# A change to a kernel

A Trainium2 kernel in raw Bass. Each change is traced through the code before it is run; then its result is given, and at the end why.

## The inputs

From the reference program:

~~~python
D_MODEL = 1024
BATCH = 1
SEQ = 512
DEPTH = 1
CHUNK = 64
POOL_GROUPS = 4
POOL_WINDOWS = (2, 4, 8, 16)
POOL_WIDTH = D_MODEL // 2
POOL_GROUP_DIM = POOL_WIDTH // POOL_GROUPS
SB_HEAD_DIM = 64
SB_HEADS = D_MODEL // 128
SB_WIDTH = SB_HEADS * SB_HEAD_DIM
SB_BLOCK = 128
MEM_LEN = 256
X_HEADS = 4
X_HEAD_DIM = D_MODEL // 16
X_WIDTH = X_HEADS * X_HEAD_DIM
N_BRANCHES = 3
D_FF = -(-8 * D_MODEL // (3 * 256)) * 256
RMS_EPS = 1e-6
IN_WIDTH = POOL_WIDTH + 3 * SB_WIDTH + X_WIDTH + N_BRANCHES * D_MODEL
DEPTH_2 = 2
N_MIXERS = 2
N_HGRN_LAYERS = (DEPTH_2 + 1) // 2
N_MLA_LAYERS = DEPTH_2 // 2
HGRN_EXPAND = 128
HGRN_HEADS = D_MODEL // HGRN_EXPAND
HGRN_VDIM = D_MODEL // HGRN_HEADS
HGRN_CHUNK = 64
MLA_HEADS = D_MODEL // 128
MLA_NOPE = 128
MLA_ROPE = 64
MLA_QK_HEAD = MLA_NOPE + MLA_ROPE
MLA_V_HEAD = 128
MLA_Q_LORA = D_MODEL // 4
MLA_KV_LORA = D_MODEL // 4
ROPE_THETA = 10000.0
Q_BLOCK = 128
D_FF_2 = 2816
FFN_CONV = 3
_drawn_inputs = setup_inputs
def setup_inputs(seed=0):
    out = dict(first_inputs(seed))
    for name, value in second_inputs(seed + 1).items():
        if name != "x":
            out[name + "_2"] = value
    return out
def setup_inputs(seed=0):
    import zlib
    import numpy as np
    out = dict(_drawn_inputs(seed))
    spreads = {}
    factors = {'pool_scale': 3.601,
     'norm_mem': 8.0,
     'norm_mix_post': 3.002,
     'norm_ffn_pre': 2.834,
     'norm_ffn_post': 4.221,
     'norm_mix_2': 5.392,
     'norm_ffn_2': 4.335,
     'hgrn_out_norm_2': 7.423,
     'mla_q_a_norm_2': 8.0,
     'mla_kv_a_norm_2': 8.0,
     'mla_q_norm_2': 8.0,
     'mla_k_norm_2': 8.0,
     'ffn_conv_b_2': 8.0}
    for name, (base, spread) in spreads.items():
        noise = np.random.default_rng([zlib.crc32(name.encode()), seed]).standard_normal(out[name].shape)
        drawn = base * np.exp(spread * noise) if base else spread * noise
        out[name] = __import__('jax').numpy.asarray(drawn.astype(out[name].dtype))
    for name, factor in factors.items():
        out[name] = (out[name] * factor).astype(out[name].dtype)
    return out
~~~

## The kernel

This version passes the check below. Parts that the changes do not touch are left out, as marked.

~~~python
from contextlib import ExitStack
import numpy as np
import concourse.bass as bass
from concourse import mybir
P = 128
S = 512
D = 1024
KD = D // P
M = 256
FF = 2816
NFF = FF // P
GROUPS = (12, NFF - 12)
# ... lines 13 to 15 left out
TILE = S
# ... lines 17 to 35 left out
_COLS = (
    ("g_mix_pre", 8), ("g_mem", 8), ("eps", 1), ("ones", 128), ("ident", 128), ("pool_scale", 4), ("g_mix_post", 8), ("g_ffn_pre", 8), ("g_ffn_post", 8),
# ... lines 38 to 52 left out
    def mark(self, *event):
        self.n += 1
        assert self.table.setdefault(event, self.n) == self.n, event
        return self.sem, 1
    def at(self, *event):
        return self.sem, self.table[event] if self.counted else 0
class NoInstruction:
    def then_inc(self, sem, by):
        return self
# ... lines 62 to 71 left out
    def wait_ge(self, sem, value):
        if self.real and self.met.get(id(sem), 0) < value:
            self.met[id(sem)] = value
            self.op.wait_ge(sem, value)
# ... lines 76 to 79 left out
class Memory:
    def __init__(self, nc, ctx):
# ... lines 82 to 93 left out
        self.ss = sb("sum_of_squares", TILE)
# ... lines 95 to 100 left out
        self.T = Signal(sem("s_tensor_done"))
        self.A = Signal(sem("s_scalar_done"))
        self.V = Signal(sem("s_vector_done"))
# ... lines 104 to 117 left out
    def col(self, name, k=0, n=1):
        c = COL[name] + k
        return self.par[:, c:c + n]
# ... lines 121 to 130 left out
    def sq_tile(self, k, width=TILE):
        return self.sq[:, k * TILE:k * TILE + width]
# ... lines 133 to 152 left out
def unit_of(m, *event):
    return m.U.table[event] - 1
def high_to(m, s, u):
    while s.unit <= min(u, m.n_units - 1):
        high(m, s)
# ... lines 158 to 162 left out
def products(m, t, out, base, pairs, start=True, stop=True):
    for n, (blk, xh, xl) in enumerate(pairs):
        c = base + blk * P
        t.op.matmul(out, m.wh[:, c:c + P], xh, start=start and n == 0, stop=False, skip_group_check=True)
        t.op.matmul(out, m.wl[:, c:c + P], xh, start=False, stop=False, skip_group_check=True)
        ins = t.op.matmul(out, m.wh[:, c:c + P], xl, start=False, stop=stop and n == len(pairs) - 1,
                          skip_group_check=True)
# ... lines 170 to 187 left out
def tokens(ap, half):
    return ap[:, half[0] * HALF:(half[0] + 1) * HALF] if half else ap
def pe_wide(m, t, kb, events, xh, xl, bank=None, half=()):
    bank = bank or m.gb
    sl = slice(kb * TILE, (kb + 1) * TILE)
    for b in range(WIDE):
        base = take_unit(m, t, b)
        ins = products(m, t, tokens(bank(b), half), base, [(kb, tokens(xh[:, sl], half), tokens(xl[:, sl], half))],
# ... lines 196 to 200 left out
def pe_sum_over_partitions(m, t, event, out, src):
    t.op.matmul(out, m.col("ones", 0, P), src, start=True, stop=True).then_inc(*m.T.mark(*event))
# ... lines 203 to 206 left out
def pe_split_sum(m, t, event, out, ones, parts):
    for n, x in enumerate(parts):
        ins = t.op.matmul(out, ones, x, start=n == 0, stop=n == 1, skip_group_check=True)
# ... lines 210 to 213 left out
def act_square(m, s, stage, j, src, width=TILE):
    if j == 0:
        s.op.activation(m.ss[:, 0:width], src, ACT.Square).then_inc(*m.A.mark(stage, "square", j))
        return
    if j > 2:
        s.wait_ge(*m.V.at(stage, "sum", j - 2))
    s.op.activation(m.sq_tile(j % 2, width), src, ACT.Square).then_inc(*m.A.mark(stage, "square", j))
# ... lines 221 to 227 left out
def dve_square_sum(m, v, stage, j, width=TILE):
    if j == 0:
        return
    v.wait_ge(*m.A.at(stage, "square", j))
    if j > 1:
        v.wait_ge(*m.V.at(stage, "sum", j - 1))
    v.op.tensor_tensor(m.ss[:, 0:width], m.ss[:, 0:width], m.sq_tile(j % 2, width), ALU.add)\
        .then_inc(*m.V.mark(stage, "sum", j))
# ... lines 236 to 243 left out
    for kb, half in pieces(stage):
# ... lines 245 to 247 left out
        pe_wide(m, t, kb, events, m.nh, m.nl, half=half)
# ... lines 249 to 254 left out
def square_place(m, j):
    return (m.ss[:, :], m.sq_tile(1), m.sq_tile(0))[j] if j < 3 else m.big_tile(j)
def pe_total_of_squares(m, t, stage):
    for j in range(VECTOR_SUMS + 1, KD):
        t.wait_ge(*m.A.at(stage, "square", j))
        t.op.matmul(m.ab(3), m.col("ones", 0, P), square_place(m, j), start=j == VECTOR_SUMS + 1, stop=False,
                    skip_group_check=True)
    t.wait_ge(*m.V.at(stage, "sum", VECTOR_SUMS))
    t.op.matmul(m.ab(3), m.col("ones", 0, P), m.ss[:, :], start=False, stop=True, skip_group_check=True)\
        .then_inc(*m.T.mark(stage, "total"))
def pe_norm_total(m, t, stage):
    t.wait_ge(*m.V.at(stage, "sum", KD - 1))
    pe_sum_over_partitions(m, t, (stage, "total"), m.ab(3), m.ss[:, :])
def act_norm_start(m, s, stage, first):
    first = unit_of(m, *first)
    high_to(m, s, first + WIDE + (3 if stage == "ffn0" else 1))
    s.tables(LOGEXP)
    s.wait_ge(*m.T.at(stage, "total"))
    act_rstd(m, s, (stage, "rstd"), m.rstd[:, :], m.ab(3), D)
    if not stage.startswith("ffn"):
        high_to(m, s, first + 2 * WIDE - (stage == "hgrn"))
# ... lines 276 to 281 left out
def pe_keep_busy(m, t, bank, widths):
    for w in widths:
        t.op.matmul(bank[:, 0:w], m.col("ones", 0, P), m.col("levels", 0, w), start=True, stop=True)
# ... lines 285 to 315 left out
def pe_memory_total(m, t):
    t.wait_ge(*m.V.at("mem", "sum", KD - 1))
    pe_sum_over_partitions(m, t, ("mem", "total"), m.ab(2, M), m.sq_tile(0, M))
# ... lines 319 to 327 left out
def act_start(m, s):
# ... lines 329 to 333 left out
    def squares(stage):
        for j in range(KD):
            (src, _, _), _ = start_tile(m, stage, j)
            if stage == "in" and j == KD // 2:
                s.wait_ge(*m.V.at("mem", "sum", KD - 1))
            s.op.activation(start_square(m, stage, j), src, ACT.Square).then_inc(*m.A.mark(stage, "square", j))
    s.tables(LOGEXP)
    s.wait_ge(m.s_raw[0], 16)
    for half in range(2):
# ... lines 343 to 351 left out
    high_to(m, s, 4)
    highs("in", (0, 1))
    high_to(m, s, 6)
# ... lines 355 to 358 left out
    s.wait_ge(*m.T.at("mem", "total"))
    act_rstd(m, s, ("mem", "rstd"), m.rstd2[:, 0:M], m.ab(2, M), D)
def dve_start(m, v):
# ... lines 362 to 370 left out
    def sums(stage, out):
        for j in range(1, KD):
            v.wait_ge(*m.A.at(stage, "square", j))
            if j > 1:
                v.wait_ge(*m.V.at(stage, "sum", j - 1))
            v.op.tensor_tensor(out, out if j > 1 else start_square(m, stage, 0), start_square(m, stage, j), ALU.add)\
                .then_inc(*m.V.mark(stage, "sum", j))
# ... lines 378 to 390 left out
    sums("mem", m.sq_tile(0, M))
    lows("in", range(4, KD))
    sums("in", m.ss[:, :])
# ... lines 394 to 407 left out
def pool_tiles(m, g):
    p, a, b = (m.sq_tile(0), m.sq_tile(1), m.ss[:, :]) if g % 2 else (m.big_tile(16), m.big_tile(17), m.rstd2)
# ... lines 410 to 413 left out
def pe_pool(m, t, g):
    bank = pool_bank(g)
    *_, src, _ = pool_tiles(m, g)
    t.wait_ge(*m.V.at("pool", "mixed", g))
# ... lines 418 to 432 left out
def dve_pool(m, v, g, between):
# ... lines 434 to 438 left out
    elif g:
        v.wait_ge(*m.T.at("in", "total"))
# ... lines 441 to 443 left out
    for k in range(g + 1):
        w = 1 << k
        v.op.tensor_copy(dst[:, 0:w], src[:, 0:w])
        v.op.tensor_tensor(dst[:, w:S], src[:, w:S], src[:, 0:S - w], ALU.add).then_inc(*m.V.mark("pool", "sum", g, k))
        if k == 0:
            between()
        v.wait_ge(*m.V.at("pool", "sum", g, k))
# ... lines 451 to 454 left out
    v.op.scalar_tensor_tensor(out=src, in0=src, scalar=1.0 / (2 << g), in1=p, op0=ALU.mult, op1=ALU.subtract)\
        .then_inc(*m.V.mark("pool", "mixed", g))
# ... lines 457 to 459 left out
def pe_cross(m, t):
# ... lines 461 to 469 left out
    def scores(tb):
        if tb:
            t.wait_ge(*m.A.at("cross", "exp", tb - 1))
        for h in range(4):
            r, tile = 64 * (h % 2), h // 2
            ins = t.op.matmul(m.ab(h % 2, M, (h // 2) * M), xq[r:r + 64, tile * TILE + tb * P:tile * TILE + (tb + 1) * P],
                              keys[r:r + 64, tile * M:(tile + 1) * M], start=h < 2, stop=h >= 2, skip_group_check=True)
# ... lines 477 to 498 left out
    for j in range(2):
        for h in (2 * j, 2 * j + 1):
            k, r = (h % 2) * 2 + h // 2, 64 * (h % 2)
            for mb in range(2):
                ins = t.op.matmul(m.a_bank[r:r + 64, j * 512:(j + 1) * 512],
                                  vals[:, j * M + mb * P + r:j * M + mb * P + r + 64],
                                  pt[:, (2 * k + mb) * TILE:(2 * k + mb + 1) * TILE], start=mb == 0, stop=mb == 1,
                                  skip_group_check=True)
# ... lines 507 to 524 left out
def act_cross(m, s):
# ... lines 526 to 534 left out
    for tb in range(TB):
# ... lines 536 to 542 left out
        if tb:
            probs(tb - 1)
            high_to(m, s, unit_of(m, "pool", tb) + SLOTS)
            act_pool(m, s, tb - 1)
    probs(TB - 1)
    high_to(m, s, unit_of(m, "stick", "q", 0) + SLOTS)
# ... lines 549 to 553 left out
    for u in range(2):
        if u:
            high_to(m, s, unit_of(m, "stick", "k", 0) + SLOTS)
# ... lines 557 to 648 left out
def pe_stick_scores(m, t, i, hh):
# ... lines 650 to 660 left out
    for kb in (0, 1, 3, 2):
        out, sl = zb[:, ZOFF[kb]:ZOFF[kb] + S - kb * P], slice(kb * P, (kb + 1) * P)
        t.op.matmul(out, keys[:, sl], queries[:, kb * P:S], start=kb != 3, stop=False, skip_group_check=True)
        t.op.matmul(out, keys[:, sl], m.ql[:, kb * P:S], start=False, stop=False, skip_group_check=True)
    for kb in range(TB):
        ins = t.op.matmul(zb[:, ZOFF[kb]:ZOFF[kb] + P], ident, mask, start=False, stop=False, skip_group_check=True)
    ins.then_inc(*m.T.mark("stick", "scores", i, hh))
def pe_stick_suffix(m, t, i, hh):
# ... lines 669 to 671 left out
    for x in stick_split(m):
        for kb in range(TB):
            for j in range(kb, TB):
                o = ZOFF[kb] + (j - kb) * P
                ins = t.op.matmul(zb[:, o:o + S - j * P], neg_tri if j == kb else neg_ones, x[:, ZOFF[j]:ZOFF[j] + S - j * P],
                                  start=False, stop=False, skip_group_check=True)
    ins.then_inc(*m.T.mark("stick", "suffix", i, hh))
def pe_stick_values(m, t, i):
# ... lines 680 to 682 left out
    for kb in range(TB):
        for hh in range(2):
            r, x = 64 * hh, lg[hh]
            ins = t.op.matmul(m.a_bank[r:r + 64, 3 * 512 + kb * P:4 * 512], vtok[:, kb * P + r:kb * P + r + 64],
                              x[:, ZOFF[kb]:ZOFF[kb] + S - kb * P], start=kb == 0, stop=kb == 3, skip_group_check=True)
# ... lines 688 to 691 left out
    for half in range(2):
# ... lines 693 to 753 left out
def act_stick(m, s, i):
    vtok = stick_tiles(m)[3]
    keep = [m.rstd2, m.ss[:, :]]
    first = unit_of(m, "stick", "v", i) - 2
# ... lines 758 to 761 left out
    def gate2(half):
        s.wait_ge(*m.V.at("stick", "gate2", i, half))
        s.op.activation(m.sq_tile(half), m.sq_tile(half), ACT.Sigmoid).then_inc(*m.A.mark("stick", "gate2", i, half))
    high_to(m, s, first + (4 if i else 3))
# ... lines 766 to 769 left out
    high_to(m, s, first + 5)
# ... lines 771 to 774 left out
    high_to(m, s, first + 6)
# ... lines 776 to 780 left out
    high_to(m, s, first + 7)
    gate2(0)
    high_to(m, s, first + 8)
    act_stick_weights(m, s, i, 0)
    high_to(m, s, first + 9)
# ... lines 786 to 789 left out
    high_to(m, s, first + 10)
# ... lines 791 to 796 left out
def dve_stick(m, v, i):
# ... lines 798 to 800 left out
    keep = [m.rstd2, m.ss[:, :]]
# ... lines 802 to 811 left out
    def gate2(half):
        v.wait_ge(*m.U.at("stick", "gate2", i, half))
        dve_scaled(m, v, m.sq_tile(half), m.gb(1)).then_inc(*m.V.mark("stick", "gate2", i, half))
        v.wait_ge(*m.A.at("stick", "gate2", i, half))
        v.wait_ge(*m.A.at("cross", "kept", 7))
        v.op.tensor_tensor(y(half), y(half), m.sq_tile(half), ALU.mult).then_inc(*m.V.mark("stick", "gated", i, half))
# ... lines 818 to 860 left out
def act_merge(m, s):
    for j in range(0, KD, 2):
        for n in range(2):
            high(m, s)
            s.tables(SIGMOID)
            s.wait_ge(*m.V.at("merge", "gate", j + n))
            s.op.activation(m.sq_tile(n), m.sq_tile(n), ACT.Sigmoid).then_inc(*m.A.mark("merge", "gate", j + n))
            if j == 0 and n == 0:
                act_stick_out(m, s, 3)
        high(m, s)
        for n in range(2):
            s.wait_ge(*m.V.at("merged", "all", j + n))
            s.op.activation(m.high_tile(j + n), m.big_tile(j + n), ACT.Copy).then_inc(*m.A.mark("merge", "high", j + n))
def dve_merge(m, v):
    for j in range(0, KD, 2):
        for n in range(2):
            v.wait_ge(*m.U.at("merge", "gate", j + n))
            if j:
                v.wait_ge(*m.V.at("merged", "all", j - 2 + n))
            dve_scaled(m, v, m.sq_tile(n), m.gb(n)).then_inc(*m.V.mark("merge", "gate", j + n))
            if j == 0 and n == 0:
                dve_stick_low_out(m, v, 3)
        for n in range(2):
            y = m.big_tile(j + n)
            v.wait_ge(*(m.U if n else m.T).at("merge", "out", j + n))
            v.wait_ge(*m.A.at("merge", "gate", j + n))
            v.op.tensor_tensor(m.sq_tile(n), m.sq_tile(n), m.gb(2 + n), ALU.mult)\
                .then_inc(*m.V.mark("merge", "gated", j + n))
            v.wait_ge(*m.V.at("merge", "gated", j + n))
            v.wait_ge(*m.V.at("merged", j + n))
            v.op.tensor_tensor(y, y, m.sq_tile(n), ALU.add).then_inc(*m.V.mark("merged", "all", j + n))
            v.wait_ge(*m.A.at("merge", "high", j + n))
            v.op.tensor_tensor(m.high_tile(j + n + 8), y, m.high_tile(j + n).bitcast(F32), ALU.subtract)\
                .then_inc(*m.V.mark("merge", "low", j + n))
def mixed_bank(m, j):
    return m.ab(j) if j < WIDE else m.gb(j % 4)
def pe_project_mix(m, t):
    hi, lo = m.bigr[:, 0:8 * TILE], m.bigr[:, 8 * TILE:16 * TILE]
    for kb in range(KD):
        t.wait_ge(*m.V.at("merge", "low", kb))
        pe_wide(m, t, kb, [("mixed", j) for j in range(WIDE)], hi, lo, m.ab)
    for j in range(WIDE, KD - 1):
        t.wait_ge(*(m.V.at("merge", "gate", 2 + j) if 3 < j < 6 else m.V.at("merge", "gated", 7 if j == 3 else 6)))
        pe_tile(m, t, ("mixed", j), mixed_bank(m, j), hi, lo)
    base = take_unit(m, t)
    for half in range(2):
        t.wait_ge(*m.A.at("mixed", "kept", 0 if half else 3))
        for kb in range(KD):
# ... lines 909 to 918 stand in the diff
    if stage == "mixed":
        return tokens(m.ab(2) if half else m.ab(3), (half,))
    return tokens(m.gb(2) if half else m.gb(0), (half,))
# ... lines 922 to 927 stand in the diff
    s.op.activation(tokens(m.sq_tile(1), (half,)), src, ACT.Square).then_inc(*m.A.mark(stage, "square", KD - 1, half))
def act_half_rstd(m, s, stage, half):
    s.tables(LOGEXP)
    s.wait_ge(*m.T.at(stage, "total", half))
    act_rstd(m, s, (stage, "rstd", half), tokens(m.rstd2, (half,)), half_total(m, stage, half), D)
def dve_half_sum(m, v, stage, half):
    out = tokens(m.ss[:, :], (half,))
    v.wait_ge(*m.A.at(stage, "square", KD - 1, half))
    v.wait_ge(*m.V.at(stage, "sum", KD - 2))
    v.op.tensor_tensor(out, out, tokens(m.sq_tile(1), (half,)), ALU.add).then_inc(*m.V.mark(stage, "sum", KD - 1, half))
def act_project_mix(m, s):
    first = unit_of(m, "mixed", 0)
    s.tables(LOGEXP)
    high_to(m, s, first + WIDE)
    for j in range(KD - 1):
        f = m.big_tile(j)
        high_to(m, s, first + SLOTS + j)
        if j == 0:
            s.wait_ge(*m.V.at("merge", "low", 7))
        s.wait_ge(*m.U.at("mixed", j))
        s.op.activation(f, mixed_bank(m, j), ACT.Copy).then_inc(*m.A.mark("mixed", "kept", j))
        s.wait_ge(*m.A.at("mixed", "kept", j))
        act_square(m, s, "mixed", j, f)
    s.wait_ge(*m.T.at("mixed", KD - 1, 0))
    act_half_square(m, s, "mixed", 0, last_mixed(m, 0))
    act_half_rstd(m, s, "mixed", 0)
    s.wait_ge(*m.U.at("mixed", KD - 1))
    act_half_square(m, s, "mixed", 1, last_mixed(m, 1))
# ... lines 956 to 964 stand in the diff
    late = fourth_unit(m, stage)
    for n, (j, half) in enumerate(pieces(stage)):
        src, hi, _ = residual_tile(m, j)
        s.wait_ge(*m.V.at(stage, "residual", j, *half))
        s.op.activation(tokens(hi, half), tokens(src, half), ACT.Identity, scale=m.col(gain, j))\
            .then_inc(*m.A.mark(*piece_event(stage, "high", j, half)))
        if n == 0 and stage == "ffn0":
            act_half_rstd(m, s, before, 1)
        if stage == "hgrn" and j >= GPSIMD_LOWS:
            s.op.activation(scaled_tile(m, j), src, ACT.Identity, scale=m.col(gain, j))\
                .then_inc(*m.A.mark(stage, "scaled", j))
        if stage == "hgrn" and half != (0,):
            s.op.activation(square_place(m, j), src, ACT.Square).then_inc(*m.A.mark(stage, "square", j))
        elif half != (0,) and j < 3:
            act_square(m, s, stage, j, src)
        if j == (4 if stage == "ffn0" else 2):
            high_to(m, s, late)
    if stage == "ffn0":
        for j in range(3, KD):
            act_square(m, s, stage, j, residual_tile(m, j)[0])
def dve_branch(m, v, before, stage, j, half, post_gain):
    h, f = tokens(residual_tile(m, j)[0], half), tokens(branch_tile(m, stage, j), half)
    for n in half or (0, 1):
        v.wait_ge(*m.A.at(before, "rstd", n))
    v.op.scalar_tensor_tensor(out=f, in0=f, scalar=m.col(post_gain, j), in1=tokens(m.rstd2, half), op0=ALU.mult,
                              op1=ALU.mult).then_inc(*m.V.mark(stage, "branch", j, *half))
    v.wait_ge(*m.V.at(stage, "branch", j, *half))
    v.op.tensor_tensor(h, h, f, ALU.add).then_inc(*m.V.mark(stage, "residual", j, *half))
def dve_last_branch(m, v, post_gain):
    j, h, f = KD - 1, residual_tile(m, KD - 1)[0], m.big_tile(KD - 1)
    for half in ((0,), (1,)):
        v.op.scalar_tensor_tensor(out=tokens(f, half), in0=last_mixed(m, *half), scalar=m.col(post_gain, j),
                                  in1=tokens(m.rstd2, half), op0=ALU.mult, op1=ALU.mult)\
            .then_inc(*m.V.mark("ffn0", "branch", j, *half))
    v.wait_ge(*m.V.at("ffn0", "branch", j, 1))
    v.op.tensor_tensor(h, h, f, ALU.add).then_inc(*m.V.mark("ffn0", "residual", j))
def dve_post_norm(m, v, before, stage, post_gain, gain):
    todo = pieces(stage)
    def low(j, half):
        if stage == "hgrn" and j >= GPSIMD_LOWS:
            return
        src, hi, lo = (tokens(x, half) for x in residual_tile(m, j))
        v.wait_ge(*m.A.at(*piece_event(stage, "high", j, half)))
        v.op.scalar_tensor_tensor(out=lo, in0=src, scalar=m.col(gain, j), in1=hi.bitcast(F32), op0=ALU.mult,
                                  op1=ALU.subtract).then_inc(*m.V.mark(*piece_event(stage, "low", j, half)))
    if stage == "ffn0":
        low(*todo[0])
    for n, (j, half) in enumerate(todo):
        if stage == "ffn0" and n == 0:
            continue
        if stage == "ffn0" and j == KD - 1:
            dve_last_branch(m, v, post_gain)
        else:
            dve_branch(m, v, before, stage, j, half, post_gain)
        if n > (stage == "ffn0"):
            low(*todo[n - 1])
    low(*todo[-1])
    if stage == "ffn0":
        dve_unit_low(m, v, fourth_unit(m, stage))
    if stage == "hgrn":
        for j in range(1, VECTOR_SUMS + 1):
            v.wait_ge(*m.A.at(stage, "square", j))
            if j > 1:
                v.wait_ge(*m.V.at(stage, "sum", j - 1))
            v.op.tensor_tensor(m.ss[:, :], m.ss[:, :], square_place(m, j), ALU.add).then_inc(*m.V.mark(stage, "sum", j))
    else:
        for j in range(1, KD):
            dve_square_sum(m, v, stage, j)
def fourth_unit(m, stage):
# ... lines 1034 to 1040 stand in the diff
    v.wait_ge(m.s_lo, u)
    v.op.tensor_tensor(m.wl[:, sl], m.raw[:, sl], m.wh[:, sl].bitcast(F32), ALU.subtract).then_inc(m.s_lo, 1)
def ffn_first(n, g, idx, half):
    return g == 0 and 2 * idx + half < WIDE
def ffn_bank(m, n, g, idx, half):
    return m.ab(half) if n == 0 and g == 0 and idx == 2 else m.gb(2 * (idx % 2) + half)
def ffn_operand(m, idx):
    return m.high_tile(idx), m.high_tile(idx + 12)
def ffn_y(m, n, idx, half):
    return m.ab(2 * (idx % 2) + half) if n else m.big_tile(8 + 2 * (idx % 2) + half)
def ffn_gate(m, idx):
    return m.big_tile(8 + 2 * (idx % 2))
def ffn_product(m, n, idx):
    return ffn_y(m, n, idx, 1) if n else ffn_gate(m, idx)
def pe_down_bank_free(m, t, n, g, b):
    stage, count = f"ffn{n}", GROUPS[g]
    if b < 4:
        t.wait_ge(*m.V.at(stage, "scaled", g, count - 2 + b // 2, b % 2))
    elif n:
        t.wait_ge(*m.V.at(stage, "low", g, count - 2 + (b - 4) // 2))
    elif g:
        t.wait_ge(*m.A.at(stage, "kept", 0, b))
    else:
        t.wait_ge(*m.A.at(stage, "rstd"))
def pe_ffn(m, t, n):
    stage = f"ffn{n}"
    pe_norm_start(m, t, stage, [(stage, "up", 0, k // 2, k % 2) for k in range(WIDE)])
    for g, count in enumerate(GROUPS):
        for idx in range(count):
            for half in range(2):
                b = 2 * (idx % 2) + half
                if ffn_first(n, g, idx, half):
                    continue
                if idx == 2 and n == 0 and g == 0:
                    t.wait_ge(*m.V.at(stage, "residual", KD - 1))
                elif idx > 1:
                    t.wait_ge(*m.V.at(stage, "scaled", g, 0 if idx == 4 and n == 0 and g == 0 else idx - 2, half))
                elif g and n == 0:
                    t.wait_ge(*m.A.at(stage, "kept", 0, b))
                elif g:
                    t.wait_ge(*m.V.at(stage, "residual", 0, b))
                out = ffn_bank(m, n, g, idx, half)
                if n == 0 and g == 0 and (idx, half) == (2, 0):
                    pe_tile(m, t, (stage, "up", g, idx, half), out, m.nh, m.nl, (0, 1, 2))
                    pe_norm_total(m, t, stage)
                    pe_tile(m, t, (stage, "up", g, idx, half), out, m.nh, m.nl, (3,))
                else:
                    pe_tile(m, t, (stage, "up", g, idx, half), out, m.nh, m.nl)
# ... lines 1089 to 1123 left out
def act_ffn(m, s, n):
# ... lines 1125 to 1129 left out
    for g, count in enumerate(GROUPS):
        s.tables(SILU)
        for idx in range(count):
            for half in range(2):
                y, c = ffn_y(m, n, idx, half), 22 * half + tile0 + idx
                s.wait_ge(*m.V.at(stage, "scaled", g, idx, half))
                if n:
# ... lines 1137 to 1140 left out
                    s.op.activation(y, m.sq_tile(half), ACT.Identity, bias=m.col(f"conv_b{n - 1}", c),
                                    scale=m.col(f"conv_w{n - 1}", 88 + c)).then_inc(*m.A.mark(stage, "tap2", g, idx, half))
                high_to(m, s, unit_of(m, stage, "up", g, idx, half) + SLOTS)
# ... lines 1144 to 1153 left out
        last = unit_of(m, stage, "out", g, KD - 1)
        if n == 1 and g == 0:
            high_to(m, s, last - 3)
            act_rope(m, s)
        high_to(m, s, last + (SLOTS - 1 if n else SLOTS - 2))
        for j in range(KD):
# ... lines 1160 to 1165 left out
            elif n == 0:
                for half in range(2):
                    s.wait_ge(*m.V.at(stage, "kept", g, j, half))
                    act_half_square(m, s, stage + "out", half, tokens(m.bank(j), (half,)))
                    if half == 0:
                        high_to(m, s, fourth_unit(m, "hgrn") - 1)
# ... lines 1172 to 1177 left out
        for half in range(2):
            act_half_rstd(m, s, "ffn0out", half)
def dve_ffn(m, v, n):
# ... lines 1181 to 1185 left out
    for g, count in enumerate(GROUPS):
        for idx in range(count):
# ... lines 1188 to 1190 left out
            for half in range(2):
                y, u, c = ffn_y(m, n, idx, half), m.sq_tile(half), 22 * half + tile0 + idx
# ... lines 1193 to 1231 left out
def dve_last_kept(m, v):
    f, ps = m.big_tile(KD - 1), m.bank(KD - 1)
    for half in range(2):
        out = tokens(ps, (half,))
        v.op.tensor_tensor(out, tokens(f, (half,)), out, ALU.add).then_inc(*m.V.mark("ffn0", "kept", 1, KD - 1, half))
        if half == 0:
            dve_square_sum(m, v, "ffn0out", KD - 2)
            dve_half_sum(m, v, "ffn0out", 0)
    dve_half_sum(m, v, "ffn0out", 1)
    dve_unit_low(m, v, fourth_unit(m, "hgrn") - 1)
def pe_post_ffn(m, t):
    t.wait_ge(*m.V.at("ffn0", "kept", 1, 1))
    pe_keep_busy(m, t, m.gb(1), (512, 256))
    pe_half_total(m, t, "ffn0out", 0)
    pe_keep_busy(m, t, m.gb(1), (128,))
    pe_half_total(m, t, "ffn0out", 1)
# ... lines 1248 to 1256 left out
def pe_fourth_tile(m, t, stage, tile, quarters):
# ... lines 1258 to 1261 left out
    if begun:
        ins.then_inc(*m.U.mark(stage, "projected", WIDE))
        t.unit += 1
def pe_project_out(m, t, stage, rest):
    for j in range(WIDE + 1, KD):
        t.wait_ge(*m.V.at(stage, "residual", j - 4))
        pe_tile(m, t, (stage, "projected", j), m.gb(j % 4), *rest)
    for j in (4, 5, 6):
        t.wait_ge(*m.V.at(stage, "residual", j))
def act_project_out(m, s, stage, gain):
    first = unit_of(m, stage, "projected", 0)
    for j in range(KD):
        high_to(m, s, first + max(j + 3, 4))
# ... lines 1275 to 1277 left out
def dve_project_out(m, v, stage, gain):
    for j in range(KD):
        dve_residual(m, v, stage, j, m.gb(j % 4), m.U.at(stage, "projected", j), gain)
# ... lines 1281 to 1297 left out
class Head:
    def __init__(self, m, i=0):
# ... lines 1300 to 1305 left out
        places = [t(17), m.sq_tile(0), m.sq_tile(1), m.col("w_mix", 0, S)]
# ... lines 1307 to 1326 left out
def pe_attend(m, t, i):
# ... lines 1328 to 1334 left out
    for c in range(TB):
        t.op.matmul(bank[:, c * P:(c + 1) * P], x.vtok[:, c * P:(c + 1) * P], x.diag[:, c * P:(c + 1) * P], start=c == 0,
                    stop=False, skip_group_check=True)
    for c, a, b in ((0, 0, 384), (1, 384, 640), (2, 640, 768)):
        ins = t.op.matmul(bank[:, (c + 1) * P:(c + 1) * P + b - a], x.vtok[:, c * P:(c + 1) * P], x.cross[:, a:b], start=False,
                          stop=c == 2, skip_group_check=True)
# ... lines 1341 to 1343 left out
def pe_finish(m, t, i):
    hi, lo, ones = head_squares(m)
    if i:
        t.wait_ge(*m.A.at("hgrn", "cross", i))
    if i == KD - 1:
        t.wait_ge(*m.A.at("hgrn", "head_square", i))
        pe_sum_over_partitions(m, t, ("hgrn", "total", i), m.ab(1), m.ss[:, :])
    else:
        t.wait_ge(*m.A.at("hgrn", "ones"))
        t.wait_ge(*m.V.at("hgrn", "square_low", i))
        pe_split_sum(m, t, ("hgrn", "total", i), m.ab(1), ones, (hi, lo))
def pe_pairs(m, t, left, right, event, bank, w):
    n = max(w, 32)
    for c in range(0, S, P):
        for o in range(0, P, n if w < 32 else 2 * n):
            rows = slice(c + o, c + o + n)
            cols = rows if w < 32 else slice(c + o + n, c + o + 2 * n)
            ins = t.op.matmul(m.ab(bank)[o:o + n, cols], left[:, rows], right[:, cols], start=c == 0, stop=c == S - P,
                              skip_group_check=True)
# ... lines 1363 to 1373 left out
def pe_across(m, t, i):
# ... lines 1375 to 1381 left out
    for kk, qq, out, first in ((kb[:, 0:P], qf[:, P:2 * P], 0, 1), (x.k0, qf[:, 2 * P:3 * P], 128, 0),
                               (x.k0, x.q3, 256, 0), (kb[:, P:2 * P], qf[:, 2 * P:3 * P], 384, 0),
                               (kb[:, P:2 * P], x.q3, 512, 1), (kb[:, 2 * P:3 * P], qf[:, 3 * P:4 * P], 640, 0)):
        ins = t.op.matmul(m.ab(1, P, out), kk, qq, start=bool(first), stop=False, skip_group_check=True)
# ... lines 1386 to 1455 left out
def pe_project_step(m, t, kb):
# ... lines 1457 to 1460 left out
    pe_wide(m, t, kb, [("ffn1", "projected", j) for j in range(WIDE)], m.bigr[:, 0:8 * TILE], m.bigr[:, 8 * TILE:16 * TILE])
# ... lines 1462 to 1474 left out
def act_attend(m, s, i):
    x = Head(m, i)
    s.wait_ge(*m.T.at("hgrn", "out", i))
    if i:
        s.wait_ge(*m.T.at("hgrn", "total", i - 1))
        s.wait_ge(*m.V.at("hgrn", "low_out", i - 1))
    s.op.activation(m.ss[:, :], out_bank(m, i), ACT.Square).then_inc(*m.A.mark("hgrn", "head_square", i))
    s.op.activation(x.o, out_bank(m, i), ACT.Copy).then_inc(*m.A.mark("hgrn", "o", i))
    if i < KD - 1:
        s.wait_ge(*m.A.at("hgrn", "head_square", i))
        s.op.activation(head_squares(m)[0], m.ss[:, :], ACT.Copy).then_inc(*m.A.mark("hgrn", "square_high", i))
def act_head_rstd(m, s, i):
    s.tables(LOGEXP)
    s.wait_ge(*m.T.at("hgrn", "total", i))
# ... lines 1489 to 1516 left out
def act_head(m, s, i):
    x = Head(m, i)
    last = i == KD - 1
    u = unit_of(m, "hgrn", "g", i) - (2 if 0 < i < KD - 1 else 0)
    if last:
        high_to(m, s, u + WIDE)
# ... lines 1523 to 1529 left out
    high_to(m, s, u + (2 if i else 3))
# ... lines 1531 to 1537 left out
    high_to(m, s, u + 3)
# ... lines 1539 to 1541 left out
    if not last:
        act_log(m, s, i + 1)
        high_to(m, s, u + 4)
# ... lines 1545 to 1554 left out
    high_to(m, s, u + 5 if not last else u + WIDE + 1)
# ... lines 1556 to 1558 left out
def act_recurrence(m, s):
    x = Head(m)
    act_norm_start(m, s, "hgrn", ("hgrn", "f", 0))
    s.op.activation(head_squares(m)[2], m.col("ones", 0, P), ACT.Copy).then_inc(*m.A.mark("hgrn", "ones"))
# ... lines 1563 to 1579 left out
    before = level_before(i, n, 4)
# ... lines 1581 to 1664 left out
def dve_head_square_low(m, v, i):
    hi, lo, _ = head_squares(m)
    v.wait_ge(*m.A.at("hgrn", "square_high", i))
    if i:
        v.wait_ge(*m.T.at("hgrn", "total", i - 1))
    v.op.tensor_tensor(lo, m.ss[:, :], hi.bitcast(F32), ALU.subtract).then_inc(*m.V.mark("hgrn", "square_low", i))
# ... lines 1671 to 1777 left out
class Latent:
    def __init__(self, m, h=0):
# ... lines 1780 to 1789 left out
        self.sqq, self.sqk, self.sqr = m.ss[:, :], m.sq_tile(0), self.krsq
        self.latent = [t(12 + k) for k in range(4)]
        self.squares = [t(5), t(6), t(3), t(4)]
        self.values = [m.rstd2, m.rstd[:, :], t(8), t(10), t(0), t(17), m.sq_tile(1), m.col("scan_keep", 0, S)]
# ... lines 1794 to 1799 left out
def pe_latent(m, t):
    x = Latent(m)
    def total(j, bank, src):
# ... lines 1803 to 1805 left out
    pe_tile(m, t, ("mla", "in", 3), m.gb(3), m.nh, m.nl, (0, 1))
    total(1, 1, x.squares[0])
    pe_tile(m, t, ("mla", "in", 3), m.gb(3), m.nh, m.nl, (2, 3))
    pe_tile(m, t, ("mla", "in", 4), m.ab(0), m.nh, m.nl, (0, 1))
    total(3, 2, x.squares[2])
    pe_tile(m, t, ("mla", "in", 4), m.ab(0), m.nh, m.nl, (2, 3))
# ... lines 1812 to 1816 left out
def act_latent(m, s):
    x = Latent(m)
    first = unit_of(m, "mla", "in", 0)
    high_to(m, s, first + WIDE + 1)
    s.tables(LOGEXP)
    def square(j):
# ... lines 1823 to 1827 left out
    square(0)
    square(1)
    square(2)
    s.wait_ge(*m.T.at("mla", "total"))
    act_rstd(m, s, ("mla", "rstd"), m.rstd[:, :], m.ab(3), D)
    high_to(m, s, first + WIDE + 2)
# ... lines 1834 to 1836 left out
    square(3)
    high_to(m, s, first + WIDE + 4)
# ... lines 1839 to 1841 left out
    high_to(m, s, first + WIDE + 5)
    s.wait_ge(*m.V.at("mla", "kr"))
    s.op.activation(x.krsq[R64, :], x.kr[R64, :], ACT.Square).then_inc(*m.A.mark("mla", "square_kr"))
    s.op.activation(x.ident, m.col("ident", 0, P), ACT.Copy)
    s.op.activation(x.mask, m.col("mla_mask", 0, P), ACT.Copy).then_inc(*m.A.mark("mla", "matrices"))
def dve_latent(m, v):
    x = Latent(m)
    def first_square(j):
        v.wait_ge(*m.A.at("mla", "square_in", j))
        v.wait_ge(*m.V.at("mla", "sum", KD - 1))
        v.op.scalar_tensor_tensor(out=x.squares[j], in0=m.ss[:, :], scalar=EPS * 256 / D, in1=x.squares[j], op0=ALU.mult,
                                  op1=ALU.add).then_inc(*m.V.mark("mla", "sum_in", j))
    def second_square(j):
        v.wait_ge(*m.A.at("mla", "square_in", j))
        v.wait_ge(*m.V.at("mla", "sum_in", j - 1))
        v.op.tensor_tensor(x.squares[j - 1], x.squares[j - 1], x.squares[j], ALU.add)\
            .then_inc(*m.V.mark("mla", "sum_in", j))
    def normed(j, factor, gain):
        v.wait_ge(*m.A.at("mla", "rstd_in", j | 1))
        v.op.scalar_tensor_tensor(out=x.latent[j], in0=m.gb(j), scalar=m.col(gain, j % 2), in1=factor, op0=ALU.mult,
                                  op1=ALU.mult).then_inc(*m.V.mark("mla", "normed_in", j))
    def low(j):
        v.wait_ge(*m.A.at("mla", "high_in", j))
        v.op.tensor_tensor(x.low(j), x.latent[j], x.high(j).bitcast(F32), ALU.subtract)\
            .then_inc(*m.V.mark("mla", "low_in", j))
    first_square(0)
    second_square(1)
    first_square(2)
    normed(0, x.factor_q, "g_qa")
    normed(1, x.factor_q, "g_qa")
    low(0)
    low(1)
    second_square(3)
    normed(2, x.factor_kv, "g_kva")
    normed(3, x.factor_kv, "g_kva")
    low(2)
    low(3)
    v.wait_ge(*m.U.at("mla", "in", 4))
    v.wait_ge(*m.A.at("mla", "rstd"))
    dve_scaled(m, v, x.kr, m.ab(0)).then_inc(*m.V.mark("mla", "kr"))
    v.wait_ge(*m.V.at("mla", "kr"))
    v.wait_ge(*m.V.at("rope"))
    v.op.scalar_tensor_tensor(out=x.stack, in0=x.kr, scalar=m.col("g_k", 1), in1=x.table, op0=ALU.mult, op1=ALU.mult)\
        .then_inc(*m.V.mark("mla", "stack"))
def pe_key_rope(m, t):
    x = Latent(m)
    t.wait_ge(*m.V.at("mla", "stack"))
    t.wait_ge(*m.V.at("mla", "normed_in", 3))
    t.op.matmul(m.gb(3), m.col("both", 0, P), x.stack, start=True, stop=True).then_inc(*m.T.mark("mla", "key_rope"))
def act_key_rope(m, s):
    x = Latent(m)
# ... lines 1893 to 1899 stand in the diff
    for name in front_order(h):
        base = take_unit(m, t)
        blk0 = 2 if name == "k" else 0
        if h and name == "q":
            t.wait_ge(*m.V.at("mla", "q_low", h - 1))
        if h:
            t.wait_ge(*{"q": m.A.at("mla", "rq", h - 1), "r": m.V.at("mla", "rotated", h - 1),
                        "k": m.V.at("mla", "normed", h - 1)}[name])
        else:
            t.wait_ge(*m.V.at("mla", "normed_in", FRONT_BANK[name]))
        t.wait_ge(*m.V.at("mla", "low_in", blk0 + 1))
        products(m, t, m.gb(FRONT_BANK[name]), base, [(kb, x.high(blk0 + kb), x.low(blk0 + kb)) for kb in range(2)])\
            .then_inc(*m.U.mark("mla", "front", name, h))
        t.unit += 1
def act_front(m, s, h):
    x = Latent(m, h)
    for name in front_order(h):
        s.wait_ge(*m.U.at("mla", "front", name, h))
        if name == "k":
            if h:
                s.wait_ge(*m.T.at("mla", "total_k", h - 1))
            s.op.activation(x.sqk, m.gb(2), ACT.Square).then_inc(*m.A.mark("mla", "square_k", h))
        elif name == "q":
            if h:
                s.wait_ge(*m.T.at("mla", "total_q", h - 1))
            s.op.activation(x.sqq, m.gb(0), ACT.Square).then_inc(*m.A.mark("mla", "square_q", h))
        else:
            if h:
                s.wait_ge(*m.V.at("mla", "sum_q", h - 1))
            s.op.activation(x.sqr[R128, :], m.gb(1)[R128, :], ACT.Square).then_inc(*m.A.mark("mla", "square_r", h))
    if h > 1:
        s.wait_ge(*m.T.at("mla", "scores", h - 2, 1))
    s.op.activation(x.q_parts[0], m.gb(0), ACT.Identity, scale=m.col("g_q", 0)).then_inc(*m.A.mark("mla", "q", h))
def dve_sum_k(m, v, h):
    x = Latent(m, h)
    v.wait_ge(*m.A.at("mla", "square_k", h))
    v.wait_ge(*m.A.at("mla", "square_kr"))
    v.op.tensor_tensor(x.sqk[R64, :], x.sqk[R64, :], x.krsq[R64, :], ALU.add).then_inc(*m.V.mark("mla", "sum_k", h))
def dve_sum_q(m, v, h):
    x = Latent(m, h)
    v.wait_ge(*m.A.at("mla", "square_r", h))
    v.wait_ge(*m.A.at("mla", "square_q", h))
    v.op.tensor_tensor(x.sqq[R128, :], x.sqq[R128, :], x.sqr[R128, :], ALU.add).then_inc(*m.V.mark("mla", "sum_q", h))
def dve_front(m, v, h):
    x = Latent(m, h)
    hi, lo = x.q_parts
    v.wait_ge(*m.A.at("mla", "q", h))
# ... lines 1947 to 1953 left out
    v.op.tensor_tensor(x.qrr[R64, :], x.qrr[R64, :], x.qrr[R128, :], ALU.add).then_inc(*m.V.mark("mla", "r_sum", h))
def pe_stats(m, t, h):
# ... lines 1956 to 1964 left out
    for tb in range(TB):
        for o in range(0, P, 32):
            ins = t.op.matmul(x.total_q[o:o + 32, tb:tb + 1], x.sqq[:, tb * P + o:tb * P + o + 32], m.col("ones"), start=tb == 0,
                              stop=tb == TB - 1, skip_group_check=True)
# ... lines 1969 to 1987 left out
    v.op.tensor_tensor(x.krn, x.krot, x.rk, ALU.mult).then_inc(*m.V.mark("mla", "k_rope", h))
def act_rotary_high(m, s, h):
    x = Latent(m, h)
    s.wait_ge(*m.V.at("mla", "r_sum", h))
# ... lines 1992 to 2011 left out
    v.op.tensor_tensor(lo, src, hi.bitcast(F32), ALU.subtract).then_inc(*m.V.mark("mla", "k_low", h, n))
def pe_values(m, t, half, blocks):
    x = Latent(m)
    base = take_unit(m, t)
    for tb in blocks:
# ... lines 2017 to 2026 left out
        for kb in range(2):
            c = base + kb * 4 * P
            hi, lo = (part(2 + kb)[:, tb * P:(tb + 1) * P] for part in (x.high, x.low))
            t.op.matmul(bank, hi, m.wh[:, c:c + 4 * P], start=kb == 0, stop=False, skip_group_check=True)
            t.op.matmul(bank, lo, m.wh[:, c:c + 4 * P], start=False, stop=False, skip_group_check=True)
            ins = t.op.matmul(bank, hi, m.wl[:, c:c + 4 * P], start=False, stop=kb == 1, skip_group_check=True)
# ... lines 2033 to 2041 left out
def pe_scores(m, t, h):
# ... lines 2043 to 2050 left out
    for qb in (3, 2, 0, 1):
# ... lines 2052 to 2058 left out
        t.op.matmul(out, q_hi[:, qb * P:n], k_hi[:, 0:n], start=qb != 0, stop=False, skip_group_check=True)
        t.op.matmul(out, q_hi[:, qb * P:n], k_lo[:, 0:n], start=False, stop=False, skip_group_check=True)
        t.op.matmul(out, q_lo[:, qb * P:n], k_hi[:, 0:n], start=False, stop=False, skip_group_check=True)
        for keys in x.kr_parts:
            t.op.matmul(out, x.r_stack[:, qb * P:n], keys[:, 0:n], start=False, stop=False, skip_group_check=True)
        ins = t.op.matmul(m.ab(0, P, SOFF[qb] + qb * P), x.ident, x.mask, start=False, stop=True, skip_group_check=True)
# ... lines 2065 to 2103 left out
def act_probs(m, s, h):
    x = Latent(m)
    s.wait_ge(*m.T.at("mla", "probs", h))
    if h:
        s.wait_ge(*m.T.at("mla", "out", h - 1))
    s.op.activation(x.pt[:, 0:512], m.ab(0, 512), ACT.Copy).then_inc(*m.A.mark("mla", "pt_first", h))
    s.op.activation(x.pt[:, 512:ZW], m.ab(0, ZW - 512, 512), ACT.Copy).then_inc(*m.A.mark("mla", "pt", h))
def pe_out(m, t, h):
# ... lines 2112 to 2116 left out
    for kb in range(TB):
        w = S - kb * P
        ins = t.op.matmul(m.ab(3, w, kb * P), x.values[4 * (h // 4) + kb][:, h % 4 * P:(h % 4 + 1) * P], x.pt[:, ZOFF[kb]:ZOFF[kb] + w],
                          start=kb == 0, stop=kb == 3, skip_group_check=True)
# ... lines 2121 to 2123 left out
    s.op.activation(m.high_tile(8 + h), m.ab(3), ACT.Copy).then_inc(*m.A.mark("mla", "kept", h))
# ... lines 2125 to 2128 left out
def pe_latent_step(m, t, kb):
# ... lines 2130 to 2134 left out
    pe_wide(m, t, kb, [("ffn2", "projected", j) for j in range(WIDE)], m.bigr[:, 8 * TILE:16 * TILE],
            m.bigr[:, 16 * TILE:24 * TILE])
def pe_heads(m, t):
# ... lines 2138 to 2148 left out
        if h:
            pe_out(m, t, h - 1)
        else:
            pe_values(m, t, 1, (3,))
        if h + 2 < KD:
            pe_front(m, t, h + 2)
        else:
            for kb in ((0, 1, 2), (4, 5))[h + 2 - KD]:
                pe_latent_step(m, t, kb)
        pe_probs(m, t, h)
        if h + 2 < KD:
            pe_stats(m, t, h + 2)
        else:
            pe_latent_step(m, t, (3, 6)[h + 2 - KD])
    pe_out(m, t, KD - 1)
    t.wait_ge(*m.A.at("mla", "rstd_k", KD - 1))
    pe_fourth_tile(m, t, "ffn2", 8, (0, 1))
    pe_latent_step(m, t, 7)
    pe_fourth_tile(m, t, "ffn2", 8, (2, 3))
    pe_project_out(m, t, "ffn2", (m.bigr[:, 8 * TILE:16 * TILE], m.bigr[:, 16 * TILE:24 * TILE]))
def act_heads(m, s):
    act_front(m, s, 0)
    act_key_rope(m, s)
    high_to(m, s, unit_of(m, "mla", "values", 0, TB - 1) + 3)
    act_values(m, s, 0, (0, 1))
    act_stats(m, s, 0)
    act_rotary_high(m, s, 0)
    act_values(m, s, 0, (2, 3))
    act_key_high(m, s, 0)
    high_to(m, s, unit_of(m, "mla", "values", 1, TB - 1))
    act_front(m, s, 1)
    high_to(m, s, unit_of(m, "mla", "values", 1, TB - 1) + 2)
    act_values(m, s, 1, (0, 1))
    act_stats(m, s, 1)
    act_rotary_high(m, s, 1)
    act_values(m, s, 1, (2,))
    projected = unit_of(m, "ffn2", "projected", 0)
    for h in range(KD):
        if h + 2 < KD:
            high_to(m, s, unit_of(m, "mla", "front", "r", h + 2))
        act_softmax(m, s, h)
        if h:
            act_keep(m, s, h - 1)
        else:
            act_values(m, s, 1, (3,))
        if h < KD - 1:
            act_key_high(m, s, h + 1)
        if h == KD - 1:
# ... lines 2197 to 2218 stand in the diff
    dve_key_low(m, v, 0, 1)
    dve_unit_low(m, v, unit_of(m, "mla", "values", 1, TB - 1))
    dve_sum_k(m, v, 1)
    dve_sum_q(m, v, 1)
    dve_front(m, v, 1)
    for h in range(KD):
# ... lines 2225 to 2230 stand in the diff
        if h < KD - 1:
            dve_rotary_low(m, v, h + 1)
        if h + 2 < KD:
            dve_sum_k(m, v, h + 2)
        if h < KD - 1:
            dve_key_low(m, v, h + 1, 0)
        if h + 2 < KD:
            dve_sum_q(m, v, h + 2)
        if h < KD - 1:
# ... lines 2240 to 2248 stand in the diff
    pe_memory(m, t)
    pe_norm_start(m, t, "in", [("cross", "q", 0), ("cross", "q", 1), ("pool", 0)])
    pe_memory_values(m, t)
    pe_cross(m, t)
    for i in range(4):
        pe_stick(m, t, i)
    pe_merge(m, t)
    pe_project_mix(m, t)
    pe_ffn(m, t, 0)
    pe_post_ffn(m, t)
    pe_recurrence(m, t)
    pe_ffn(m, t, 1)
    pe_latent(m, t)
    pe_heads(m, t)
    pe_ffn(m, t, 2)
def scalar_program(m, s):
    act_start(m, s)
    act_norm_start(m, s, "in", ("cross", "q", 0))
    act_memory_values(m, s)
    act_cross(m, s)
    for i in range(4):
        act_stick(m, s, i)
    act_merge(m, s)
    act_project_mix(m, s)
    act_post_norm(m, s, "mixed", "ffn0", "g_ffn_pre")
    act_ffn(m, s, 0)
    act_post_norm(m, s, "ffn0out", "hgrn", "g_mix2_0")
    act_recurrence(m, s)
    act_ffn(m, s, 1)
    act_latent(m, s)
    act_heads(m, s)
    act_ffn(m, s, 2)
def vector_program(m, v):
    dve_start(m, v)
    dve_memory_values(m, v)
    dve_cross(m, v)
    for i in range(4):
        dve_stick(m, v, i)
    dve_merge(m, v)
    dve_project_mix(m, v)
    dve_post_norm(m, v, "mixed", "ffn0", "g_mix_post", "g_ffn_pre")
    dve_ffn(m, v, 0)
    dve_post_norm(m, v, "ffn0out", "hgrn", "g_ffn_post", "g_mix2_0")
    dve_recurrence(m, v)
    dve_ffn(m, v, 1)
    dve_latent(m, v)
    dve_heads(m, v)
# ... lines 2296 to 2318 left out
def sync_program(m, q):
# ... lines 2320 to 2340 left out
    for j in range(KD):
        sl = slice(j * TILE, (j + 1) * TILE)
        q.wait_ge(*m.V.at("ffn2", "residual", 1, j))
# ... lines 2344 to 2385 left out
    mla = w["mla_w_in_2"][0]
    full += [tile(mla, j * P) for j in range(4)] + [rope(mla, 4 * P)]
    before = len(full)
# ... lines 2389 to 2402 left out
def parameters(w):
# ... lines 2404 to 2424 left out
    mat("ones", np.ones((P, P)))
    mat("neg_tri", -(r >= c).astype(np.float32))
    mat("neg_ones", -np.ones((P, P)))
# ... lines 2428 to 2444 left out
    mat("one", np.ones((P, 1)))
# ... lines 2446 to 2452 left out
        m.n_units, m.before = n_full + N_SHORT, before
# ... lines 2454 to 2485 left out
    full, short, before = weight_units(w)
# ... lines 2487 to 2499 left out
~~~

## The check

Each version is built for the chip and then run in the instruction-level simulator with its race detector on. The run must end, and the outputs must be finite and agree with the reference within bounds. A version can fail by a data race, a semaphore race, a deadlock, NaN or inf, wrong values, a read of memory that it has not written, or a refusal by the build. The simulator fills memory that was never written with NaN and refuses most reads of bytes that still belong to an earlier tile. The race detector takes semaphore waits and drains, with what follows from them, as order. Queue order serves between TensorE's matmuls and transposes, except in the row-tile case below; on another engine it does not order a compute instruction's write after an earlier compute instruction's read, whatever the distance. It also counts as data races, when nothing orders them, two engines on one PSUM bank and 32-partition quadrant, reads included; two matmuls from different row tiles of one tiling mode into one bank and quadrant; and two Pool instructions in which different Q7 cores both read or both write the same 16 partitions, the cores being counted from each operand's start partition. A wait on an engine's compute instruction covers its earlier compute instructions. Most reads of SBUF or PSUM bytes last written under another tensor's name are refused, padding included.

## Change 1, to the kernel above

~~~diff
--- before.py
+++ after.py
@@ -909,10 +909,10 @@
             pair = (kb, tokens(m.high_tile(kb), (half,)), tokens(m.high_tile(8 + kb), (half,)))
             ins = products(m, t, last_mixed(m, half), base, [pair], start=kb == 0, stop=kb == KD - 1)
             if half and kb == 4:
-                pe_half_total(m, t, "mixed", 0)
+                pe_mixed_total(m, t, 0)
         ins.then_inc(*(m.U.mark("mixed", KD - 1) if half else m.T.mark("mixed", KD - 1, 0)))
     t.unit += 1
-    pe_half_total(m, t, "mixed", 1)
+    pe_mixed_total(m, t, 1)
 def last_mixed(m, half):
     return tokens(m.ab(0) if half else m.gb(3), (half,))
 def half_total(m, stage, half):
@@ -922,6 +922,13 @@
 def pe_half_total(m, t, stage, half):
     t.wait_ge(*m.V.at(stage, "sum", KD - 1, half))
     pe_sum_over_partitions(m, t, (stage, "total", half), half_total(m, stage, half), tokens(m.ss[:, :], (half,)))
+def pe_mixed_total(m, t, half):
+    out, ones = half_total(m, "mixed", half), m.col("ones", 0, P)
+    t.wait_ge(*m.V.at("mixed", "sum", KD - 2))
+    t.op.matmul(out, ones, tokens(m.ss[:, :], (half,)), start=True, stop=False, skip_group_check=True)
+    t.wait_ge(*m.A.at("mixed", "square", KD - 1, half))
+    t.op.matmul(out, ones, tokens(m.sq_tile(1), (half,)), start=False, stop=True, skip_group_check=True)\
+        .then_inc(*m.T.mark("mixed", "total", half))
 def act_half_square(m, s, stage, half, src):
     if half == 0:
         s.wait_ge(*m.V.at(stage, "sum", KD - 3))
@@ -956,9 +963,7 @@
 def dve_project_mix(m, v):
     for j in range(KD - 1):
         dve_square_sum(m, v, "mixed", j)
-    dve_half_sum(m, v, "mixed", 0)
     dve_branch(m, v, "mixed", "ffn0", 0, (0,), "g_mix_post")
-    dve_half_sum(m, v, "mixed", 1)
 def branch_tile(m, stage, j):
     return m.bank(j) if stage == "hgrn" and j >= WIDE else m.big_tile(j)
 def act_post_norm(m, s, before, stage, gain):
@@ -1034,7 +1039,7 @@
     return unit_of(m, *(("ffn0", "up", 0, 0, 0) if stage == "ffn0" else ("hgrn", "f", 0))) + WIDE
 def units_by_vector(m):
     return (fourth_unit(m, "ffn0"), fourth_unit(m, "hgrn") - 1, unit_of(m, "mla", "values", 1, TB - 1),
-            unit_of(m, "ffn2", "projected", 1))
+            unit_of(m, "ffn2", "projected", 2))
 def dve_unit_low(m, v, u):
     sl = slice(u % SLOTS * UNIT, (u % SLOTS + 1) * UNIT)
     v.wait_ge(m.s_hi, u + 1)
@@ -1893,7 +1898,7 @@
     s.wait_ge(*m.T.at("mla", "key_rope"))
     s.op.activation(x.krot, m.gb(3), ACT.Copy).then_inc(*m.A.mark("mla", "key_rope"))
 def front_order(h):
-    return ("q", "r", "k") if h < 1 else ("k", "q", "r")
+    return ("q", "r", "k") if h < 1 else ("q", "k", "r")
 FRONT_BANK = {"q": 0, "r": 1, "k": 2}
 def pe_front(m, t, h):
     x = Latent(m)
@@ -2197,22 +2202,21 @@
             high_to(m, s, projected + 3)
         if h + 2 < KD:
             act_front(m, s, h + 2)
+        act_probs(m, s, h)
         if h == KD - 3:
             high_to(m, s, projected + 1)
-        act_probs(m, s, h)
-        if h == KD - 3:
-            high_to(m, s, projected + 2)
         if h + 2 < KD:
             act_stats(m, s, h + 2)
             act_rotary_high(m, s, h + 2)
+        if h == KD - 3:
+            high_to(m, s, projected + 2)
     act_keep(m, s, KD - 1)
     high_to(m, s, unit_of(m, "ffn2", "projected", 2) + 3)
     act_project_out(m, s, "ffn2", "g_ffn2_1")
 def dve_heads(m, v):
     dve_sum_q(m, v, 0)
+    dve_sum_k(m, v, 0)
     dve_front(m, v, 0)
-    v.wait_ge(*m.V.at("mla", "r_sum", 0))
-    dve_sum_k(m, v, 0)
     dve_keys(m, v, 0)
     dve_rotary_low(m, v, 0)
     dve_key_low(m, v, 0, 0)
@@ -2225,6 +2229,8 @@
         dve_maxima(m, v, h)
         if h < KD - 1:
             dve_keys(m, v, h + 1)
+        if h == KD - 2:
+            dve_unit_low(m, v, unit_of(m, "ffn2", "projected", 2))
         dve_softmax(m, v, h)
         if h:
             dve_keep(m, v, h - 1)
@@ -2240,9 +2246,6 @@
             dve_key_low(m, v, h + 1, 1)
         if h + 2 < KD:
             dve_front(m, v, h + 2)
-        if h == KD - 3:
-            v.wait_ge(*m.V.at("mla", "r_sum", KD - 1))
-            dve_unit_low(m, v, unit_of(m, "ffn2", "projected", 1))
     dve_keep(m, v, KD - 1)
     dve_project_out(m, v, "ffn2", "g_ffn2_1")
 def tensor_program(m, t):
~~~

### Trace

1. The diff, hunk by hunk.
 - (a) `pe_half_total` becomes `pe_mixed_total` for "mixed": two matmuls per half into `ab(3)` and `ab(2)`, reading `m.ss` and `sq_tile(1)`.
 - (b) `dve_project_mix` loses both `dve_half_sum` calls, and with them their A waits and V marks.
 - (c) The fourth unit in `units_by_vector` goes from projected 1 to projected 2 (`s_hi`, `s_lo`, `wl`).
 - (d) `front_order` for h>=1 goes from k,q,r to q,k,r (banks 0, 2, 1).
 - (e) At h=5, ACT runs `act_probs` first, and `high_to(projected+2)` comes after `act_rotary_high`.
 - (f) `dve_sum_k(0)` moves ahead of `dve_front(0)`, and the `r_sum` 0 wait is removed.
 - (g) `dve_unit_low` moves from the end of h=5 to h=6 after `dve_keys`, and the `r_sum` 7 wait is removed.

2. Which banks does (a) use, and are they free? `pe_project_out` starts at `WIDE + 1` and waits on `residual j - 4`, so WIDE is 3. Mixed tiles 0..6 therefore sit in ab(0), ab(1), ab(2), gb(3), gb(0), gb(1), gb(2). The last tile uses gb(3) for half 0 and ab(0) for half 1. Before half 0 PE waits on A kept 3, which covers kept 2, so ab(2) has been read. No mixed tile uses ab(3); its earlier stick data was consumed in the merge.

3. Accumulation in (a). Half 0: `start=True` on `ss[:, 0:256]`, then `start=False` on `sq_tile(1)[:, 0:256]`, into the same columns of ab(3). The Trainium skill's PSUM page says a first matmul clears its bank's bits, and that the next one without the flag adds. The half-1 projection group interrupted at kb=4 is in ab(0), another bank. The sum is squares 0..6 plus square 7, the same quantity as before. Both operands already serve as matmul inputs elsewhere: `m.ss` in `pe_norm_total`, `sq_tile(0, M)` in `pe_memory_total`.

4. Producers in (a). `m.ss` is last written at V sum 6, and PE waits on `at("mixed","sum",KD-2)`. Half of `sq_tile(1)` is written by `act_half_square`, and PE waits on `at("mixed","square",KD-1,half)`. ACT's half-0 square needs T mixed 7,0, marked before half 1 starts. Its half-1 square needs U mixed 7, marked before `pe_mixed_total(m, t, 1)`. Between the two squares ACT asks for total 0, which PE issues at kb=4. There is no cycle.

5. What did the removed DVE sums protect? The next writer of `m.ss` is `act_square` j=0 of ffn0, which has no wait of its own. It is skipped on piece (0,(0,)), and `act_half_rstd(m, s, before, 1)` runs at n=0, waiting on T total 1. That mark is on the last matmul, so the reads of `ss` and `sq_tile(1)` are finished. `sq_tile(0)`, rewritten at j=2, was read by V sum 6; T total waited on that, and ACT waited on T.

6. DVE side of (b). `dve_branch` waits on A rstd 0, which follows ACT's copies and its square of tile 0. `dve_last_branch` reads gb(3) and ab(0). An earlier branch waited on A rstd 1, and ACT's square 7,1 and U mixed 7 precede that. PE's next writes to gb(0..2) come after its wait on A square 7,1, which covers kept 4..6. No printed line waits on V ("mixed","sum",7,half) any longer; `pe_half_total` remains for "ffn0out", whose sums are still made.

7. (d) on PE at h=1, 4 and 7. q waits on q_low h-1 and rq h-1, k on normed h-1, r on rotated h-1. k only gains predecessors. q loses the earlier normed h-1 wait: does gb(0) need it? gb(0)'s printed readers are ACT square_q and q, plus whatever q_low follows. q_low h-1 covers the hi copy it subtracts, and rq covers the total's reader. Where `total_k` sits is left out, so nothing printed shows a gb(0) access beyond rq. The low_in wait is met: h=0 already waited on index 3.

8. (d) on ACT. square_q waits on T total_q h-1, square_k on T total_k h-1, square_r on V sum_q h-1, each in its own branch. DVE waits on square_k for sum_k, and on square_r and square_q for sum_q, all by event. Is there a cycle at h=7? PE's k waits on V normed 6, which is in DVE iteration 5 before softmax 5, while PE's probs 5 comes after the front. The order holds. r stays last, so `unit_of(... "r", h + 2)` still names the last front unit. The weight layout lines are left out. It already has to follow a different order for h=0, and no printed line fixes it apart from `front_order`.

9. (c), (e) and (g) together. ACT at h=5: probs 5 needs PE probs 5 (DVE softmax 5); stats 7 needs sums 7; rotary_high 7 needs r_sum 7. All of these are in DVE iteration 5. Then comes high projected+2. DVE at h=6 runs maxima 6 and keys 7, then waits on `s_hi` >= projected+3 and `s_lo` >= projected+2. Pool supplies projected 0 and 1. PE needs unit projected 2 at its first latent step in iteration 6, after out 5 and before probs 6; DVE's low comes before softmax 6. Nothing DVE needs before its low is issued by PE after that step. Pool's own loop is left out, but the list it must skip is changed in the same hunk.

10. Was the `r_sum` 7 wait there for a reason? `dve_front` ends with `qrr[R64] + qrr[R128]`, two SBUF inputs that start in different quadrants if those names mean partitions 0..63 and 64..127. The Trainium skill's Vector page says a later two-input instruction that does not wait on such an instruction can hang. The new low waits on `s_hi`, which ACT raises only after `act_rotary_high(7)`, whose first line waits on `V.at("mla","r_sum",h)`. The order survives through ACT.

11. The same question for (f). `dve_sum_k(0)` now follows `dve_sum_q(0)`, whose inputs share R128, so that instruction is not of the dangerous kind. `dve_keys(0)` now follows `dve_front(0)` with no printed `r_sum` wait. Its last line is `krot * rk` and its start is left out. Later heads run `dve_front`, `dve_maxima`, `dve_keys`, so only maxima differs. This cannot be settled from the printed lines and stays as residual risk. Data for sum_k(0) is safe: it waits on square_k and square_kr, and writes `sqk[R64]`, which front does not name in any printed line.

12. Weighing. No certain fault was found. The riskiest new access is PE reading `sq_tile(1)` directly, with ACT later rewriting it and `ss`; the rstd half 1 wait on T total 1 closes it. Next come the q-first order, whose statistics banks are unseen, and keys(0) after front(0). The forecast is that the version should pass.

Verdict before the run: it passes the check (chance of passing: 82 in 100).

### Result

The version failed with a data race.

~~~text
RaceCondition: Serialization hazard (Vector (DVE) instruction with SBUF inputs in different quadrants then Vector (DVE) read through the second SBUF read interface): the earlier instruction is DVE instruction #1114 and engine DVE is only synchronized with DVE instructions through #1113 when the current instruction issues; the earlier instruction's two SBUF tensor inputs start in different quadrants (groups of 32 partitions), the current one has two SBUF tensor inputs or may run in a two-port perf mode (trn2: and reads a quadrant of the earlier one's second input), and the engine does not wait until it is empty before any instruction after the earlier one, the current one included: it can hang.
Earlier instruction:
I-6569 : DVE TensorTensor wait:S[s_vector_done]>=942 out=[dt.float32@scratch_set+2560:[[10240, 64], [1, 512]]] in=[dt.float32@scratch_set+2560:[[10240, 64], [1, 512]], dt.float32@scratch_set+657920:[[10240, 64], [1, 512]]] op=AluOpType.add  update:S[s_vector_done]++1
Current instruction:
I-6572 : DVE TensorTensor out=[dt.float32@scratch_set+4608:[[10240, 128], [1, 512]]] in=[dt.float32@scratch_set+1024:[[10240, 128], [1, 512]], dt.float32@scratch_set+5632:[[10240, 128], [1, 512]]] op=AluOpType.mult  update:S[s_vector_done]++1
~~~

## Trying a fix

Step 11's open risk is the fault: I-6569 adds `qrr[R64]` and `qrr[R128]`, 655360 = 64 × 10240 bytes apart, and I-6572 is likely `krot * rk` in `dve_keys(0)`. DVE is synchronised only through #1113, not #1114. A repair supplies the `r_sum` 0 wait between them, leaving the reorder intact.

~~~diff
--- before.py
+++ after.py
@@ -2218,4 +2218,5 @@
     dve_sum_k(m, v, 0)
     dve_front(m, v, 0)
+    v.wait_ge(*m.V.at("mla", "r_sum", 0))
     dve_keys(m, v, 0)
     dve_rotary_low(m, v, 0)
~~~

The wait covers the add itself, so every Vector instruction from `dve_keys(0)` on starts after it. The event is marked earlier in the same program, so no count changes and no deadlock follows. The other removed wait, on `r_sum` 7, is replaced through ACT for the moved low, and heads before it already run front, maxima, keys without one. What remains is a later fault hidden by the first, such as the q-first order. Chance of passing: 85 in 100.

The patched version passed the check.

The run confirms the wait in this place, though not on a chip: the patch cures the fault. It gives back one removed wait of hunk (f); `dve_sum_k(0)` stays ahead of `dve_front(0)`. The distance of 655360 counts elements, not bytes: it is 64 rows of 10240 elements. That the multiply is `krot * rk` rests on left-out lines. The check also accepted `dve_maxima(6)` and `dve_keys(7)` after `dve_front(7)`. No run tested the other hunks alone.

## Why change 1 failed

By the message, and by the Trainium skill's Vector engine page, a Vector add with SBUF inputs in different quadrants needs a wait on it, an explicit drain or a held instruction, no later than the instruction that reads its second input's quadrant through the second interface. The deleted `r_sum` 0 wait did that. A chip could hang as well: the message finds no instruction after the add, the multiply included, for which the engine waits until it is empty. The multiply's inputs and output all start in quadrant 0, where the add's first input and its output start, so by the page's model the add gives no reason to hold it.

The trace in hindsight. Step 11 stood on the spot. It wrote that `dve_keys(0)` follows `dve_front(0)` "with no printed `r_sum` wait" and then left it as residual risk.

The printed code gave more. `act_heads` calls `act_stats(m, s, 0)` before `act_rotary_high(m, s, 0)`, and the latter's first wait is the only printed ACT wait on `r_sum`. A wait on the statistics feeding `rk` would therefore likely not cover the add. The printed multiply of `x.krot` and `x.rk`, likely the last line of `dve_keys`, has two tensor inputs, and the deleted wait served no printed data read in `dve_sum_k`, which suggests a guard for this hazard.

Step 10 recognised the dangerous add and closed it only for the moved `dve_unit_low`, through ACT. It skipped `dve_maxima(6)` and `dve_keys(7)`, which come first after `dve_front(7)`. The patched version passed with those unchanged, so the verdict there holds but the argument was incomplete.

Step 12 put this place third among the risks, though it was the only one of the three where a wait had been deleted while the Vector instructions it separated stayed. The waits removed by (b) went together with the sums they served.

To carry over. When a change deletes or moves a Vector self-wait after an instruction whose two SBUF inputs start in different quadrants, find another wait that covers it, an explicit drain or a held instruction, no later than the next Vector instruction that reads a quadrant of its second input through the second read interface. Do this even when the two share no data.
